# A change to a kernel

A Trainium2 kernel in Tile for eight cores. Each change is traced through the code before it is run; then its result is given, and at the end why.

## The inputs

From the reference program:

~~~python
D_MODEL = 1024
BATCH = 1
SEQ = 1024
DEPTH = 1
GRID_W = 64
CTX_LEN = 256
N_MIXERS = 2
N_HY_LAYERS = (DEPTH + N_MIXERS - 1) // N_MIXERS
N_ML_LAYERS = DEPTH // N_MIXERS
EPS = 1e-6
SHORT_W = 3
HY_EMB_BANDS = 16
HY_EMB_DIM = 1 + 2 * HY_EMB_BANDS
HY_FILTER_WIDTH = 64
HY_MAX_DECAY = math.log(1e-2) / 0.3
HY_MIN_DECAY = math.log(1e-2) / 1.5
ML_INNER = 2 * D_MODEL
ML_HEADS = 4
ML_HEAD_DIM = ML_INNER // ML_HEADS
ML_QKV_BLOCK = 4
ML_N_BLOCKS = ML_INNER // ML_QKV_BLOCK
ML_CHUNK = 128
ML_NORM_EPS = 1e-5
FFN_HIDDEN = 2816
kernel_name = 'hyena_mlstm_prefix_dit'
~~~

The reference program's inputs, by name, type and shape, before any split over the cores:

~~~text
x: bfloat16 [1, 1024, 1024]
c: bfloat16 [1, 1024]
ctx: bfloat16 [1, 256, 1024]
c_ctx: bfloat16 [1024]
mod_w: bfloat16 [1, 1024, 6144]
mod_b: bfloat16 [1, 6144]
norm_g: bfloat16 [1, 2, 1024]
final_g: bfloat16 [1024]
hy_w_in: bfloat16 [1, 1024, 3072]
hy_b_in: bfloat16 [1, 3072]
hy_sc_w: bfloat16 [1, 3, 3072]
hy_sc_b: bfloat16 [1, 3072]
hy_f_w1: bfloat16 [1, 33, 64]
hy_f_b1: bfloat16 [1, 64]
hy_f_w2: bfloat16 [1, 64, 64]
hy_f_b2: bfloat16 [1, 64]
hy_f_w3: bfloat16 [1, 64, 64]
hy_f_b3: bfloat16 [1, 64]
hy_f_wout: bfloat16 [1, 64, 2048]
hy_freq: bfloat16 [1, 64]
hy_bias: bfloat16 [1, 1024]
hy_w_out: bfloat16 [1, 1024, 1024]
hy_b_out: bfloat16 [1, 1024]
ml_w_in: bfloat16 [0, 1024, 4096]
ml_conv_w: bfloat16 [0, 3, 2048]
ml_conv_b: bfloat16 [0, 2048]
ml_wq: bfloat16 [0, 512, 4, 4]
ml_wk: bfloat16 [0, 512, 4, 4]
ml_wv: bfloat16 [0, 512, 4, 4]
ml_w_gate: bfloat16 [0, 6144, 16]
ml_b_gate: bfloat16 [0, 16]
ml_norm_w: bfloat16 [0, 2048]
ml_skip: bfloat16 [0, 2048]
ml_w_down: bfloat16 [0, 2048, 1024]
ffn_w_up: bfloat16 [1, 1024, 5632]
ffn_conv_w: bfloat16 [1, 3, 3, 2816]
ffn_conv_b: bfloat16 [1, 2816]
ffn_w_down: bfloat16 [1, 2816, 1024]
~~~

## The kernel

This version passes the check below.

~~~python
import math
import ml_dtypes
import numpy as np
import concourse.bass as bass
from concourse import mybir
BF = mybir.dt.bfloat16
F32 = mybir.dt.float32
ACT = mybir.ActivationFunctionType
ALU = mybir.AluOpType
G8 = [list(range(8))]
S8 = ("core_a", "core_b", "hbm")
CB = [(0, 128), (128, 128), (256, 96)]
H = math.sqrt(0.5)
EPS = 1e-6
SYNC = mybir.DependencyInfo(mybir.DependencyClass.Sync, mybir.DependencyReason.DATA)
def input_shard_spec():
    return {
        "x": (None, S8, None),
        "c": (None, S8),
        "mod_w": (None, S8, None),
        "hy_bias": (None, S8),
        "ffn_conv_w": (None, None, None, S8),
        "ffn_conv_b": (None, S8),
    }
def _bf(a):
    return np.ascontiguousarray(np.asarray(a, dtype=np.float32).astype(ml_dtypes.bfloat16))
def _dft_tables():
    j = np.arange(256)
    p = np.arange(128)
    ks = [8 * p, 4 + 8 * p] + [k1 + 8 * (p + 128 * hb) for k1 in (1, 2, 3) for hb in range(2)]
    ks = np.stack(ks)
    th = 2 * np.pi * ((j[:, None, None] * ks[None]) % 2048) / 2048
    c, s = np.cos(th), np.sin(th)
    s[:, 0, 0] = (-1.0) ** j
    w = np.full((8, 128), 2 / 2048.0)
    w[0, 0] = 1 / 2048.0
    ic = np.transpose(c, (1, 2, 0)) * w[:, :, None]
    isn = np.transpose(s, (1, 2, 0)) * w[:, :, None]
    tf = np.stack([c, s], axis=1).reshape(2, 128, 2, 8, 128).transpose(1, 0, 2, 3, 4)
    ti = np.stack([isn, ic], axis=2).transpose(1, 0, 2, 3)
    return _bf(tf), _bf(ti)
def _pos():
    L = 1024
    t = np.linspace(0.0, 1.0, L, dtype=np.float32)[:, None]
    w = (2.0 * math.pi * np.arange(L, dtype=np.float32)[:, None] / L).astype(np.float32)
    bands = np.linspace(1e-4, 15, 16, dtype=np.float32)[None, :]
    pos = np.concatenate([t, np.cos(bands * w), -np.sin(bands * w)], axis=-1).astype(np.float32)
    mx, mn = math.log(1e-2) / 0.3, math.log(1e-2) / 1.5
    deltas = np.linspace(mn, mx, 1024, dtype=np.float32)
    dec = np.exp(-t * np.abs(deltas)[None, :])
    dec = dec.reshape(8, 128, 8, 128).transpose(2, 1, 0, 3)
    return np.ascontiguousarray(pos.T.reshape(33, 8, 128).transpose(1, 0, 2)), _bf(dec)
def kernel(tc, ins, outs):
    nc = tc.nc
    ins = {k: v[:] for k, v in ins.items()}
    tf_np, ti_np = _dft_tables()
    pos_np, dec_np = _pos()
    eye = np.eye(128, dtype=np.float32)
    eyes_np = _bf(np.stack([eye, -eye, H * eye, -H * eye], axis=1))
    tf_d = nc.inline_tensor(tf_np, name="c_tf")
    ti_d = nc.inline_tensor(ti_np, name="c_ti")
    tin_d = nc.inline_tensor(np.ascontiguousarray(-ti_np[:, 2:8, 0, :]), name="c_tin")
    tfn_d = nc.inline_tensor(np.ascontiguousarray(-tf_np[:, :, 1, 2:8, :]), name="c_tfn")
    pos_d = nc.inline_tensor(pos_np, name="c_pos")
    dec_d = nc.inline_tensor(dec_np, name="c_dec")
    eyes_d = nc.inline_tensor(eyes_np, name="c_eyes")
    from contextlib import ExitStack
    with ExitStack() as es:
        P = es.enter_context(tc.sbuf_pool(name="main", bufs=1))
        PS = es.enter_context(tc.psum_pool(name="ps", bufs=1))
        def sb(shape, dt, name, tag=None):
            return P.tile(shape, dt, name=name, tag=tag or name)
        def psb(name="mm", bufs=7):
            return PS.tile([128, 512], F32, name=name, tag=name, bufs=bufs)
        def pst():
            return PS.tile([128, 512], BF, name="tr", tag="mm", bufs=7)
        def after(inst, earlier):
            tc.add_manual_dep(inst.ins, earlier.ins.name, SYNC, reason="load order")
        bulk = []
        def ld(out, in_, dep=None, dist=3):
            i = nc.sync.dma_start(out=out, in_=in_)
            if len(bulk) >= dist:
                after(i, bulk[-dist])
            if dep is not None:
                after(i, dep)
            bulk.append(i)
            return i
        crow = sb([1, 128], BF, "crow")
        nc.sync.dma_start(out=crow[:], in_=ins["c"])
        eyes = sb([128, 4, 128], BF, "eyes")
        nc.sync.dma_start(out=eyes[:, 0, :], in_=eyes_d[:, 0, :])
        ident, nident, hident, nhident = (eyes[:, i, :] for i in range(4))
        xo = sb([128, 1024], BF, "xo")
        nc.sync.dma_start(out=xo[:], in_=ins["x"][0])
        mw1 = sb([128, 16, 128], BF, "mw1")
        nc.sync.dma_start(out=mw1[:], in_=ins["mod_w"][0][:, 0:2048].rearrange("p (j n) -> p j n", n=128))
        rt = sb([128, 128], BF, "rt")
        nc.vector.memset(rt[:], 0.0)
        def row(r0, ap, eng=None):
            (eng or nc.gpsimd).dma_start(out=rt[r0:r0 + ap.shape[0], 0:ap.shape[1]], in_=ap)
        fr4 = sb([4, 64], BF, "fr4")
        for i, n in enumerate(("hy_f_b1", "hy_f_b2", "hy_f_b3", "hy_freq")):
            nc.gpsimd.dma_start(out=fr4[i:i + 1, :], in_=ins[n])
        fw1b = sb([33, 64], BF, "fw1b")
        nc.sync.dma_start(out=fw1b[:], in_=ins["hy_f_w1"][0])
        fw23b = sb([64, 2, 64], BF, "fw23b")
        nc.sync.dma_start(out=fw23b[:, 0, :], in_=ins["hy_f_w2"][0])
        nc.sync.dma_start(out=fw23b[:, 1, :], in_=ins["hy_f_w3"][0])
        pid = nc.sync.partition_id()
        def own(n):
            return bass.ds(pid * n, n)
        post = sb([33, 128], F32, "post")
        nc.sync.dma_start(out=post[:], in_=pos_d[:, :, :][bass.ds(pid, 1)].rearrange("o a b -> (o a) b"))
        win = sb([128, 8, 3, 128], BF, "win")
        winv = ins["hy_w_in"][0].rearrange("(k p) (s n) -> p k s n", p=128, s=3)
        def ld_win(s, dep=None):
            ld(win[:, :, s, :], winv[:, :, s, own(128)], dep=dep)
        ld_win(1)
        ld_win(2)
        rtb = sb([16, 128], BF, "rtb")
        nc.vector.memset(rtb[:], 0.0)
        rt2 = sb([48, 128], BF, "rt2")
        nc.vector.memset(rt2[:], 0.0)
        def rowd(r0, n, ap):
            nc.sync.dma_start(out=rtb[r0:r0 + n, :], in_=ap)
        rowd(0, 3, ins["hy_b_in"][0].rearrange("(k n) -> k n", k=3)[:, own(128)])
        rowd(3, 9, ins["hy_sc_w"][0].rearrange("s (k n) -> (s k) n", k=3)[:, own(128)])
        nc.sync.dma_start(out=rtb[15:16, :], in_=ins["hy_bias"])
        rowd(12, 3, ins["hy_sc_b"][0].rearrange("(k n) -> k n", k=3)[:, own(128)])
        row(8, ins["norm_g"].rearrange("o i (k p) -> (o i k) p", p=128))
        row(32, ins["mod_b"].rearrange("o (k p) -> (o k) p", p=128))
        dmy = sb([128, 4], F32, "dmy")
        nc.vector.memset(dmy[:], 1.0)
        epsc = sb([128, 1], F32, "epsc")
        nc.vector.memset(epsc[:], EPS)
        def warm(func, src):
            nc.scalar.activation(dmy[0:1, 1:2], src, func, scale=0.0, bias=dmy[0:1, 0:1])
        warm(ACT.Silu, dmy[0:1, 0:1])
        ones = sb([128, 128], BF, "ones")
        nc.vector.memset(ones[:], 1.0)
        negh = sb([128, 1], F32, "negh")
        nc.vector.memset(negh[:], -0.5)
        srow = sb([1, 128], BF, "srow")
        nc.scalar.activation(srow[:], crow[:], ACT.Silu)
        pt0 = psb()
        nc.tensor.matmul(pt0[:, 0:1], srow[:], ones[0:1, 0:1], start=True, stop=True)
        scT = sb([128, 1], BF, "scT")
        nc.vector.tensor_copy(scT[:], pt0[:, 0:1])
        def rsqrt(out, in_):
            nc.vector.tensor_scalar(out, in_, 1.0 / 1024, EPS, ALU.mult, ALU.add)
            nc.gpsimd.tensor_tensor(out, out, negh[:], ALU.pow)
        ss = sb([128, 2], F32, "ss")
        rst = sb([128, 1], F32, "rst")
        junk = sb([128, 2, 1024], BF, "junk")
        nc.scalar.activation(junk[:, 0, 0:512], xo[:, 0:512], ACT.Square, accum_out=ss[:, 0:1])
        nc.vector.scalar_tensor_tensor(out=junk[:, 1, 0:512], in0=xo[:, 512:1024], scalar=1.0, in1=xo[:, 512:1024], op0=ALU.mult, op1=ALU.mult, accum_out=ss[:, 1:2])
        nc.vector.tensor_tensor(rst[:], ss[:, 0:1], ss[:, 1:2], ALU.add)
        rsqrt(rst[:], rst[:])
        dgx = sb([128, 128], BF, "dgx")
        nc.vector.tensor_scalar(dgx[:], ident, rst[:], None, ALU.mult)
        uo = sb([128, 8, 128], BF, "uo")
        for h in range(2):
            ps = psb()
            for d in range(4):
                dd = 4 * h + d
                nc.tensor.matmul(ps[:, d * 128:(d + 1) * 128], xo[:, dd * 128:(dd + 1) * 128], dgx[:], start=True, stop=True)
            o = uo[:, 4 * h:4 * h + 4].rearrange("p d t -> p (d t)")
            if h == 0:
                nc.vector.tensor_copy(o, ps[:])
            else:
                ulast = nc.scalar.copy(o, ps[:])
        ug = [sb([128, 8, 4, 128], BF, f"ug{i}", f"xs{i}") for i in range(2)]
        m1g = sb([128, 8, 16], F32, "m1g")
        h3g = sb([64, 8, 128], BF, "h3g")
        ccm = tc.collective(replica_groups=G8, shared_outs=[t[:] for t in ug] + [m1g[:], h3g[:]], sems=4)
        cc = ccm.__enter__()
        def spin(n):
            ps = psb()
            for _ in range(n):
                nc.tensor.matmul(ps[:], ones[:], xo[:, 0:512], start=True, stop=True)
        pf = pst()
        nc.tensor.transpose(pf[0:64, 0:4], fr4[:], ident[0:4, 0:4])
        fp = sb([64, 4], F32, "fp")
        nc.vector.tensor_copy(fp[:], pf[0:64, 0:4])
        frs = sb([64, 4], F32, "frs")
        nc.vector.tensor_scalar(frs[:, 3:4], fp[:, 3:4], 1.0 / (2 * math.pi), None, ALU.mult)
        nc.vector.tensor_scalar(frs[:, 0:3], fp[:, 0:3], frs[:, 3:4], None, ALU.mult)
        fw1 = sb([33, 64], F32, "fw1")
        nc.vector.tensor_copy(fw1[:], fw1b[:])
        fw23 = sb([64, 2, 64], F32, "fw23")
        nc.vector.tensor_copy(fw23[:], fw23b[:])
        MAGIC = 12582912.0
        def mlp(l, hin):
            ps = psb()
            w = fw1[:] if l == 0 else fw23[:, l - 1, :]
            nc.tensor.matmul(ps[0:64, 0:128], w, hin[:], start=True, stop=True)
            u = sb([64, 128], F32, f"fu{l}")
            nc.vector.tensor_scalar(u[:], ps[0:64, 0:128], frs[:, 3:4], frs[:, l:l + 1], ALU.mult, ALU.add)
            rr = sb([64, 128], F32, f"frr{l}")
            nc.vector.tensor_scalar(rr[:], u[:], MAGIC, MAGIC, ALU.add, ALU.subtract)
            nc.vector.tensor_tensor(u[:], u[:], rr[:], ALU.subtract)
            hcur = sb([64, 128], F32 if l < 2 else BF, f"fh{l}")
            nc.scalar.activation(hcur[:], u[:], ACT.Sin, scale=6.283185)
            spin(4 if l else 3)
            return hcur
        pm1 = psb()
        for j in range(16):
            nc.tensor.matmul(pm1[:, j:j + 1], mw1[:, j, :], scT[:], start=True, stop=True)
        m1s = sb([128, 16], F32, "m1s")
        nc.vector.tensor_copy(m1s[:], pm1[:, 0:16])
        pta = sb([128, 80], F32, "pta")
        ptr0 = pst()
        nc.tensor.transpose(ptr0[:, 0:80], rt[0:80, :], ident[0:80, 0:80])
        nc.vector.tensor_copy(pta[:], ptr0[:, 0:80])
        hcur = mlp(0, post)
        cc.remote_dma_broadcast_einops(m1g[:], m1s[:], remote_sem=cc.sems[2], repeat="R p f -> S p R f")
        for i in range(2):
            cc.remote_dma_broadcast_einops(ug[i][:].rearrange("p r d t -> p r (d t)"), uo[:, 4 * i:4 * i + 4].rearrange("p d t -> p (d t)"), remote_sem=cc.sems[i], repeat="R p f -> S p R f")
        wo = sb([64, 2, 128], BF, "wo")
        ld(wo[:], ins["hy_f_wout"][0].rearrange("a (s n) -> a s n", s=2)[:, :, own(128)])
        dec = sb([128, 8, 128], BF, "dec")
        ld(dec[:], dec_d[:, :, :, :][bass.ds(pid, 1)].rearrange("o a b c -> (o a) b c"))
        ld_win(0)
        ld(eyes[:, 1:4, :], eyes_d[:, 1:4, :])
        tf = sb([128, 2, 2, 8, 128], BF, "tf")
        for jb in range(2):
            ld(tf[:, jb], tf_d[:, jb])
        tfn = sb([128, 2, 6, 128], BF, "tfn")
        ld(tfn[:], tfn_d[:, :, :, :])
        mw2 = [sb([128, 16, 128], BF, f"mw2{i}") for i in range(2)]
        for i in range(2):
            ld(mw2[i][:], ins["mod_w"][0][:, 2048 + 2048 * i:4096 + 2048 * i].rearrange("p (j n) -> p j n", n=128))
        ti = sb([128, 8, 2, 256], BF, "ti")
        ld(ti[:, 0:4], ti_d[:, 0:4])
        ld(ti[:, 4:8], ti_d[:, 4:8])
        tin = sb([128, 6, 256], BF, "tin")
        ld(tin[:], tin_d[:, :, :])
        wout = sb([128, 8, 1024], BF, "wout")
        wov = ins["hy_w_out"][0].rearrange("(k p) n -> p k n", p=128)
        for i in range(4):
            ld(wout[:, 2 * i:2 * i + 2], wov[:, 2 * i:2 * i + 2])
        wup = sb([128, 8, 2, 352], BF, "wup")
        wupv = ins["ffn_w_up"][0].rearrange("(k p) (s n) -> p k s n", p=128, s=2)
        for s in (1, 0):
            for kk in range(2):
                ld(wup[:, 4 * kk:4 * kk + 4, s, :], wupv[:, 4 * kk:4 * kk + 4, s, own(352)])
        fgbc = sb([128, 1024], BF, "fgbc")
        ld(fgbc[:], ins["final_g"].unsqueeze(0).broadcast_to([128, 1024]))
        cw = ins["ffn_conv_w"][0].rearrange("a b c -> (a b) c")
        for i, (c0, cn) in enumerate(CB):
            ld(rt2[9 * i:9 * i + 9, 0:cn], cw[:, c0:c0 + cn])
            ld(rt2[27 + i:28 + i, 0:cn], ins["ffn_conv_b"][:, c0:c0 + cn])
        ld(rt2[32:40, :], ins["hy_b_out"].rearrange("o (k p) -> (o k) p", p=128))
        wdn = []
        wdv = ins["ffn_w_down"][0].rearrange("(r n) d -> n r d", n=352)
        def load_wdn(i, tag, dep=None):
            c0, cn = CB[i]
            t = sb([128, 8, 1024], BF, f"wdn{i}", tag)
            for hh in range(4):
                ld(t[0:cn, 2 * hh:2 * hh + 2, :], wdv[c0:c0 + cn, 2 * hh:2 * hh + 2, :], dep=dep if hh == 0 else None)
            wdn.append(t)
        load_wdn(0, "wdn0")
        load_wdn(1, "wdn1")
        for i, t in ((2, m1g), (0, ug[0]), (1, ug[1])):
            cc.wait_inc(cc.sems[i], 16, acquire=[t[:]])
        hcur = mlp(1, hcur)
        mod1 = sb([128, 16], F32, "mod1")
        nc.vector.tensor_reduce(mod1[:], m1g[:].rearrange("p r j -> p j r"), mybir.AxisListType.X, ALU.add)
        nc.vector.tensor_tensor(mod1[:], mod1[:], pta[:, 32:48], ALU.add)
        A1 = sb([128, 8], F32, "A1")
        a1i = nc.vector.scalar_tensor_tensor(out=A1[:], in0=mod1[:, 8:16], scalar=1.0, in1=pta[:, 8:16], op0=ALU.add, op1=ALU.mult)
        sh1b = sb([128, 8], BF, "sh1b")
        nc.vector.tensor_copy(sh1b[:], mod1[:, 0:8])
        bin_ = sb([128, 3], F32, "bin")
        def fold(s):
            pb = psb()
            for k in range(8):
                nc.tensor.matmul(pb[:, 0:1], win[:, k, s, :], sh1b[:, k:k + 1], start=(k == 0), stop=(k == 7))
            nc.vector.tensor_tensor(bin_[:, s:s + 1], pb[:, 0:1], ptb[:, s:s + 1], ALU.add)
            for k in range(8):
                w = win[:, k, s, :]
                (nc.vector if s else nc.gpsimd).tensor_scalar(w, w, A1[:, k:k + 1], None, ALU.mult)
        ptb = sb([128, 16], F32, "ptb")
        ptr1 = pst()
        nc.tensor.transpose(ptr1[:, 0:16], rtb[:], ident[0:16, 0:16])
        nc.vector.tensor_copy(ptb[:], ptr1[:, 0:16])
        fold(1)
        hcur = mlp(2, hcur)
        cc.remote_dma_broadcast_einops(h3g[:], hcur[:], remote_sem=cc.sems[3], repeat="R p f -> S p R f")
        cc.wait_inc(cc.sems[3], 16, acquire=[h3g[:]])
        ccm.__exit__(None, None, None)
        dsc = sb([128, 9, 128], BF, "dsc")
        for i in range(9):
            after(nc.vector.tensor_scalar(dsc[:, i], ident, ptb[:, 3 + i:4 + i], None, ALU.mult), a1i)
        pp = sb([128, 3, 1026], BF, "pp")
        nc.gpsimd.memset(pp[:, :, 0:1], 0.0)
        nc.gpsimd.memset(pp[:, :, 1025:1026], 0.0)
        x0c = sb([128, 1024], BF, "x0c")
        x1c = sb([128, 1024], BF, "x1c")
        z = sb([128, 1024], BF, "z")
        def proj(s, ps, kk, qs=(0, 1), dep=None):
            for q in qs:
                for k in range(4 * kk, 4 * kk + 4):
                    i = nc.tensor.matmul(ps[q][:], win[:, k, s, :], ug[kk][:, 4 * q:4 * q + 4, k % 4, :], start=(k == 0), stop=(k == 7))
                    if dep is not None:
                        after(i, dep)
                if kk == 1:
                    nc.scalar.activation(pp[:, s, 1 + q * 512:1 + (q + 1) * 512], ps[q][:], ACT.Identity, bias=bin_[:, s:s + 1])
            return i
        def sconv(s):
            for q in range(2):
                ps = psb()
                for tap in range(3):
                    nc.tensor.matmul(ps[:], dsc[:, tap * 3 + s], pp[:, s, q * 512 + tap:q * 512 + tap + 512], start=(tap == 0), stop=(tap == 2))
                sl = slice(q * 512, (q + 1) * 512)
                if s == 2:
                    nc.vector.scalar_tensor_tensor(out=z[:, sl], in0=ps[:], scalar=ptb[:, 12 + s:13 + s], in1=x1c[:, sl], op0=ALU.add, op1=ALU.mult)
                else:
                    if s == 1:
                        nc.scalar.activation(x1c[:, sl], ps[:], ACT.Identity, bias=ptb[:, 13:14])
                    else:
                        nc.scalar.activation(x0c[:, sl], ps[:], ACT.Identity, bias=rinv[:, 1:2], scale=rinv[:, 0:1])
        pj = {s: [psb(), psb()] for s in (1, 2)}
        proj(1, pj[1], 0)
        fold(2)
        proj(1, pj[1], 1)
        proj(2, pj[2], 0)
        ff = sb([128, 2, 8, 128], BF, "ff")
        fabs = sb([128, 2, 8, 128], BF, "fabs")
        wof = wo[:].rearrange("p a b -> p (a b)")
        for b in range(0, 8, 2):
            ps = psb()
            for i in range(2):
                fflast = nc.tensor.matmul(ps[:, i * 256:(i + 1) * 256], h3g[:, b + i, :], wof, start=True, stop=True)
            pv = ps[:].rearrange("p (b a c) -> p a b c", b=2, a=2)
            nc.vector.tensor_tensor(ff[:, :, b:b + 2, :], pv, dec[:, b:b + 2, :].unsqueeze(1).broadcast_to([128, 2, 2, 128]), ALU.mult)
            if b == 0:
                nc.vector.memset(ff[0:1, 1, 0, :], 0.0)
        for i in range(2):
            nc.scalar.activation(fabs[:, i], ff[:, i], ACT.Abs)
        fold(0)
        proj(2, pj[2], 1, dep=fflast)
        eo = sb([128, 2, 4, 256], BF, "eo")
        f_ = ff[:, 0].rearrange("p (a j) c -> p a (j c)", a=4)
        g_ = ff[:, 1].rearrange("p (a j) c -> p a (j c)", a=4)
        nc.vector.tensor_tensor(eo[:, 0], f_, g_, ALU.add)
        nc.vector.tensor_tensor(eo[:, 1], f_, g_, ALU.subtract)
        kc = sb([128, 2, 2, 256], BF, "kc")
        kb = sb([128, 3, 2, 2, 256], BF, "kb")
        tmp = sb([128, 4, 2, 256], BF, "ktmp")
        z0, z1, z2, z3 = (eo[:, :, a] for a in range(4))
        s02, s13, hs, hd = (tmp[:, i] for i in range(4))
        tt = nc.vector.tensor_tensor
        tt(s02, z0, z2, ALU.add)
        tt(s13, z1, z3, ALU.add)
        tt(kc[:, 0], s02, s13, ALU.add)
        tt(kc[:, 1], s02, s13, ALU.subtract)
        tt(kb[:, 1, 0], z0, z2, ALU.subtract)
        tt(kb[:, 1, 1], z1, z3, ALU.subtract)
        nc.vector.tensor_scalar(hs, s13, H, None, ALU.mult)
        nc.vector.tensor_scalar(hd, kb[:, 1, 1], H, None, ALU.mult)
        tt(kb[:, 0, 0], z0, hd, ALU.add)
        tt(kb[:, 0, 1], z2, hs, ALU.add)
        tt(kb[:, 2, 0], z0, hd, ALU.subtract)
        tt(kb[:, 2, 1], hs, z2, ALU.subtract)
        sconv(1)
        sconv(2)
        pj0 = [psb(), psb()]
        proj(0, pj0, 0)
        proj(0, pj0, 1)
        psn = psb()
        for i in range(16):
            nc.tensor.matmul(psn[:, 0:1], fabs[:, i // 8, i % 8, :], ones[:, 0:1], start=(i == 0), stop=(i == 15))
        bnT = sb([128, 1], BF, "bnT")
        nc.vector.tensor_tensor(bnT[:], psn[:, 0:1], ptb[:, 15:16], ALU.mult)
        rinv = sb([128, 2], F32, "rinv")
        nc.vector.reciprocal(rinv[:, 0:1], psn[:, 0:1])
        nc.vector.tensor_tensor(rinv[:, 1:2], rinv[:, 0:1], ptb[:, 12:13], ALU.mult)
        psr = psb()
        nc.tensor.matmul(psr[0:1, 0:128], bnT[:], ident, start=True, stop=True)
        bnrm = sb([1, 128], BF, "bnrm")
        nc.vector.tensor_copy(bnrm[:], psr[0:1, 0:128])
        pm2 = psb()
        for j in range(32):
            nc.tensor.matmul(pm2[:, j:j + 1], mw2[j // 16][:, j % 16, :], scT[:], start=True, stop=True)
        m2s = sb([128, 32], F32, "m2s")
        nc.vector.tensor_copy(m2s[:], pm2[:, 0:32])
        m2g = sb([128, 8, 32], F32, "m2g")
        with tc.collective(replica_groups=G8, shared_outs=[m2g[:]], sems=1) as cc:
            cc.remote_dma_broadcast_einops(m2g[:], m2s[:], remote_sem=cc.sems[0], repeat="R p f -> S p R f")
            cc.wait_inc(cc.sems[0], 16, acquire=[m2g[:]])
        def dft(real, pair, nimag, rim, gi, extra=None):
            ps = psb()
            for bb in range(2):
                blk = 2 * gi + bb
                r = ps[:, bb * 256:bb * 256 + 128]
                i_ = ps[:, bb * 256 + 128:bb * 256 + 256]
                rl = [(tf[:, jb, 0, blk, :], real(0, bb, jb) if gi == 0 else pair(gi - 1, 0, jb)) for jb in range(2)]
                if gi == 0:
                    il = [(tf[:, jb, 1, blk, :], real(1, bb, jb)) for jb in range(2)]
                else:
                    rl += [(tfn[:, jb, blk - 2, :], nimag(gi - 1, jb)) for jb in range(2)]
                    il = [(tf[:, jb, 0, blk, :], pair(gi - 1, 1, jb)) for jb in range(2)]
                    il += [(tf[:, jb, 1, blk, :], rim(gi - 1, jb)) for jb in range(2)]
                if extra is not None:
                    rl.append(extra)
                for out, lst in ((r, rl), (i_, il)):
                    for n, (a, b) in enumerate(lst):
                        nc.tensor.matmul(out, a, b, start=(n == 0), stop=(n == len(lst) - 1))
            return ps
        KK = sb([128, 8, 2, 128], BF, "KK", "mw20")
        KD = sb([128, 128], BF, "KD")
        def half(ap, jb):
            return ap[:, jb * 128:(jb + 1) * 128]
        for gi in (0, 2, 1, 3):
            ps = dft(lambda w, cc_, jb: half(kc[:, cc_, w], jb), lambda c, i, jb: half(kb[:, c, i, i], jb), lambda c, jb: half(kb[:, c, 1, 0], jb), lambda c, jb: half(kb[:, c, 0, 1], jb), gi, (ones[0:1, :], bnrm[:]))
            nc.scalar.copy(KK[:, 2 * gi:2 * gi + 2].rearrange("p b s c -> p (b s c)"), ps[:])
            if gi == 0:
                psq = psb()
                for jb in range(2):
                    nc.tensor.matmul(psq[0:1, 0:128], tf[:, jb, 1, 0, 0:1], half(kc[:, 0, 0], jb), start=(jb == 0), stop=False)
                nc.tensor.matmul(psq[0:1, 0:128], ones[0:1, 0:1], bnrm[:], start=False, stop=True)
                nc.vector.tensor_copy(KD[:], KK[:, 0, 0, :])
                nc.vector.memset(KK[0:1, 0, 1, :], 0.0)
                nc.vector.tensor_copy(KD[0:1, :], psq[0:1, 0:128])
        zc = sb([128, 2, 2, 128], BF, "zc")
        zb = sb([128, 3, 2, 2, 128], BF, "zb")
        I, N, HI, NH = ident, nident, hident, nhident
        combos = [
            (zc[:], [{0: I, 1: I, 2: I, 3: I}, {0: I, 1: N, 2: I, 3: N}]),
            (zb[:, 1], [{0: I, 2: N}, {1: I, 3: N}]),
            (zb[:, 0], [{0: I, 1: HI, 3: NH}, {1: HI, 2: I, 3: HI}]),
            (zb[:, 2], [{0: I, 1: NH, 3: HI}, {1: HI, 2: N, 3: HI}]),
        ]
        for ci, (dst, rows) in enumerate(combos):
            ps = psb()
            for o, coef in enumerate(rows):
                for jb in range(2):
                    off = (o * 2 + jb) * 128
                    its = sorted(coef.items())
                    for n, (a, m) in enumerate(its):
                        t0 = a * 256 + jb * 128
                        nc.tensor.matmul(ps[:, off:off + 128], z[:, t0:t0 + 128], m, start=(n == 0), stop=(n == len(its) - 1))
            if ci % 2 == 1:
                nc.vector.tensor_copy(dst.rearrange("p a b c -> p (a b c)"), ps[:])
            else:
                nc.scalar.copy(dst.rearrange("p a b c -> p (a b c)"), ps[:])
        Y = sb([128, 8, 2, 128], BF, "Y", "mw1")
        for gi in (0, 2, 1, 3):
            ps = dft(lambda w, cc_, jb: zc[:, cc_, jb, :], lambda c, i, jb: zb[:, c, i, jb, :], lambda c, jb: zb[:, c, 1, jb, :], lambda c, jb: zb[:, c, 0, jb, :], gi)
            Z = P.tile([128, 2, 2, 128], BF, name="Z", tag="Z", bufs=2)
            nc.scalar.copy(Z[:].rearrange("p a b c -> p (a b c)"), ps[:])
            m1 = P.tile([128, 2, 2, 128], BF, name="cm1", tag="cm1", bufs=2)
            m2 = P.tile([128, 2, 2, 128], BF, name="cm2", tag="cm2", bufs=2)
            sl = slice(2 * gi, 2 * gi + 2)
            k1b = KK[:, sl, 0, :].unsqueeze(2).broadcast_to([128, 2, 2, 128])
            k2b = KK[:, sl, 1, :].unsqueeze(2).broadcast_to([128, 2, 2, 128])
            nc.vector.tensor_tensor(m1[:], Z[:], k1b, ALU.mult)
            if gi == 0:
                nc.vector.tensor_tensor(m1[:, 0, 1, :], Z[:, 0, 1, :], KD[:], ALU.mult)
            nc.vector.tensor_tensor(m2[:], Z[:], k2b, ALU.mult)
            nc.vector.tensor_tensor(Y[:, sl, 0, :], m1[:, :, 0, :], m2[:, :, 1, :], ALU.subtract)
            nc.vector.tensor_tensor(Y[:, sl, 1, :], m1[:, :, 1, :], m2[:, :, 0, :], ALU.add)
        sconv(0)
        gsb = sb([128, 4, 2, 256], BF, "gsb", "junk")
        for gi, slot in ((0, 0), (2, 1), (1, 2), (3, 3)):
            ps = psb()
            if gi == 0:
                for blk in range(2):
                    o = ps[:, blk * 256:(blk + 1) * 256]
                    nc.tensor.matmul(o, Y[:, blk, 0, :], ti[:, blk, 1, :], start=True, stop=False)
                    nc.tensor.matmul(o, Y[:, blk, 1, :], ti[:, blk, 0, :], start=False, stop=True)
            else:
                gc, gs = ps[:, 0:256], ps[:, 256:512]
                for n, blk in enumerate((2 * gi, 2 * gi + 1)):
                    nc.tensor.matmul(gc, Y[:, blk, 0, :], ti[:, blk, 1, :], start=(n == 0), stop=False)
                    nc.tensor.matmul(gc, Y[:, blk, 1, :], ti[:, blk, 0, :], start=False, stop=(n == 1))
                for n, blk in enumerate((2 * gi, 2 * gi + 1)):
                    nc.tensor.matmul(gs, Y[:, blk, 0, :], tin[:, blk - 2, :], start=(n == 0), stop=False)
                    nc.tensor.matmul(gs, Y[:, blk, 1, :], ti[:, blk, 1, :], start=False, stop=(n == 1))
            nc.scalar.copy(gsb[:, slot].rearrange("p a b -> p (a b)"), ps[:])
        spin(14)
        ve = nc.vector
        uv = sb([128, 2, 256], BF, "uv")
        ve.tensor_tensor(uv[:, 0], gsb[:, 0, 0], gsb[:, 0, 1], ALU.add)
        ve.tensor_tensor(uv[:, 1], gsb[:, 0, 0], gsb[:, 0, 1], ALU.subtract)
        eA = sb([128, 2, 256], BF, "eA")
        eB = sb([128, 2, 256], BF, "eB")
        ve.tensor_tensor(eA[:], uv[:], gsb[:, 1], ALU.add)
        ve.tensor_tensor(eB[:], uv[:], gsb[:, 1], ALU.subtract)
        pr = sb([128, 2, 256], BF, "pr")
        qt = sb([128, 2, 256], BF, "qt")
        ve.tensor_tensor(pr[:], gsb[:, 2], gsb[:, 3], ALU.add)
        ve.tensor_tensor(qt[:], gsb[:, 2], gsb[:, 3], ALU.subtract)
        yb = sb([128, 4, 256], BF, "yb", "z")
        ml = sb([128, 2, 256], BF, "ml")
        ve.tensor_tensor(yb[:, 0], eA[:, 0], pr[:, 0], ALU.add)
        ve.tensor_tensor(yb[:, 2], eB[:, 0], qt[:, 1], ALU.add)
        ve.tensor_tensor(ml[:, 0], pr[:, 1], qt[:, 0], ALU.add)
        ve.tensor_tensor(ml[:, 1], pr[:, 1], qt[:, 0], ALU.subtract)
        ve.scalar_tensor_tensor(out=yb[:, 1], in0=ml[:, 0], scalar=H, in1=eA[:, 1], op0=ALU.mult, op1=ALU.add)
        ve.scalar_tensor_tensor(out=yb[:, 3], in0=ml[:, 1], scalar=H, in1=eB[:, 1], op0=ALU.mult, op1=ALU.add)
        qq = sb([128, 1024], BF, "qq", "x1c")
        ve.tensor_tensor(qq[:], yb[:].rearrange("p a b -> p (a b)"), x0c[:], ALU.mult)
        qg = sb([128, 8, 128], BF, "qg")
        with tc.collective(replica_groups=G8, shared_outs=[qg[:]], sems=1) as cc:
            cc.remote_dma_broadcast_einops(qg[:], qq[:], remote_sem=cc.sems[0], rearrange="R p (S f) -> S p R f")
            cc.wait_inc(cc.sems[0], 16, acquire=[qg[:]])
        mod2 = sb([128, 32], F32, "mod2")
        nc.vector.tensor_reduce(mod2[:], m2g[:].rearrange("p r j -> p j r"), mybir.AxisListType.X, ALU.add)
        nc.vector.tensor_tensor(mod2[:], mod2[:], pta[:, 48:80], ALU.add)
        g1, sh2, g2 = mod2[:, 0:8], mod2[:, 8:16], mod2[:, 24:32]
        A2 = sb([128, 8], F32, "A2")
        nc.vector.scalar_tensor_tensor(out=A2[:], in0=mod2[:, 16:24], scalar=1.0, in1=pta[:, 16:24], op0=ALU.add, op1=ALU.mult)
        ptc = sb([128, 48], F32, "ptc")
        ptr = pst()
        nc.tensor.transpose(ptr[:, 0:48], rt2[0:48, :], ident[0:48, 0:48])
        nc.vector.tensor_copy(ptc[:], ptr[:, 0:48])
        gb = sb([128, 8], F32, "gb")
        nc.vector.tensor_tensor(gb[:], g1, ptc[:, 32:40], ALU.mult)
        xT = sb([128, 8, 128], F32, "xT", "ff")
        for d in range(8):
            ptx = pst()
            nc.tensor.transpose(ptx[:, 0:128], xo[:, d * 128:(d + 1) * 128], ident)
            nc.scalar.activation(xT[:, d], ptx[:, 0:128], ACT.Identity, bias=gb[:, d:d + 1])
        dcw = sb([128, 27, 128], BF, "dcw", "pp")
        x1T = sb([128, 8, 128], F32, "x1T", "fabs")
        sq = sb([128, 8, 128], BF, "sq", "dec")
        pss = PS.tile([128, 512], F32, name="acc", tag="acc", bufs=1)
        for d in range(8):
            ps = psb()
            for r in range(8):
                nc.tensor.matmul(ps[:, 0:128], wout[:, r, d * 128:(d + 1) * 128], qg[:, r, :], start=(r == 0), stop=(r == 7))
            nc.vector.scalar_tensor_tensor(out=x1T[:, d], in0=ps[:, 0:128], scalar=g1[:, d:d + 1], in1=xT[:, d], op0=ALU.mult, op1=ALU.add)
            nc.scalar.activation(sq[:, d], x1T[:, d], ACT.Square)
        for d in range(8):
            nc.tensor.matmul(pss[:, 0:128], ones[:], sq[:, d], start=(d == 0), stop=(d == 7))
        rs2 = sb([128, 128], F32, "rs2")
        ln2 = sb([128, 128], F32, "ln2")
        nc.scalar.activation(ln2[:], pss[:, 0:128], ACT.Ln, scale=1.0 / 1024, bias=epsc[:])
        nc.scalar.activation(rs2[:], ln2[:], ACT.Exp, scale=-0.5)
        warm(ACT.Silu, rs2[0:1, 0:1])
        u2 = sb([128, 8, 128], BF, "u2", "uo")
        for d in range(8):
            t = P.tile([128, 128], F32, name="u2t", tag="u2t", bufs=3)
            nc.vector.scalar_tensor_tensor(out=t[:], in0=x1T[:, d], scalar=A2[:, d:d + 1], in1=rs2[:], op0=ALU.mult, op1=ALU.mult)
            nc.scalar.activation(u2[:, d], t[:], ACT.Identity, bias=sh2[:, d:d + 1])
        u2g = [sb([128, 8, 4, 128], BF, f"u2g{i}", f"xs{i}") for i in range(2)]
        with tc.collective(replica_groups=G8, shared_outs=[t[:] for t in u2g], sems=2) as cc:
            for i in range(2):
                cc.remote_dma_broadcast_einops(u2g[i][:].rearrange("p r d t -> p r (d t)"), u2[:, 4 * i:4 * i + 4].rearrange("p d t -> p (d t)"), remote_sem=cc.sems[i], repeat="R p f -> S p R f")
            for i in range(2):
                cc.wait_inc(cc.sems[i], 16, acquire=[u2g[i][:]])
        gpad = sb([128, 3, 18, 66], BF, "gpad", "tf")
        nc.gpsimd.memset(gpad[:], 0.0)
        sg = sb([128, 3, 1024], BF, "sg", "win")
        hid = sb([128, 3, 1024], BF, "hid", "kb")
        nc.gpsimd.memset(hid[96:128, 2, :], 0.0)
        hg = sb([128, 3, 8, 128], BF, "hg", "ti")
        PE_TAPS = [(0, 1), (0, 1, 2), (0, 1, 2, 3)]
        for c in range(3):
            for tap in PE_TAPS[c]:
                i = 9 * c + tap
                nc.vector.tensor_scalar(dcw[:, i], ident, ptc[:, i:i + 1], None, ALU.mult)
        def up(ps, s, c, q, kk):
            c0, cn = CB[c]
            for k in range(4 * kk, 4 * kk + 4):
                i = nc.tensor.matmul(ps[0:cn, :], wup[:, k, s, c0:c0 + cn], u2g[kk][:, 4 * q:4 * q + 4, k % 4, :], start=(k == 0), stop=(k == 7))
            return i
        gps = {}
        for c in range(3):
            for q in range(2):
                gps[c, q] = psb()
                first = up(gps[c, q], 1, c, q, 0)
                if c == 0 and q == 0:
                    load_wdn(2, "wout", first)
        for c in range(3):
            cn = CB[c][1]
            for q in range(2):
                up(gps[c, q], 1, c, q, 1)
                nc.scalar.copy(gpad[0:cn, c, 1 + 8 * q:9 + 8 * q, 1:65], gps[c, q][0:cn, :].rearrange("p (r x) -> p r x", x=64))
        def conv_gate(c):
            cn = CB[c][1]
            acc = sb([128, 1024], F32, f"cacc{c}", ("mw1", "junk", "ktmp")[c])
            rest = [t for t in range(9) if t not in PE_TAPS[c]]
            def win_(tap, r0, nr):
                dy, dx = tap // 3, tap % 3
                return gpad[0:cn, c, r0 + dy:r0 + dy + nr, dx:dx + 64]
            for q in range(2):
                ps = psb()
                for n, tap in enumerate(PE_TAPS[c]):
                    nc.tensor.matmul(ps[0:cn, :], dcw[0:cn, 9 * c + tap, 0:cn], win_(tap, 8 * q, 8), start=(n == 0), stop=(n == len(PE_TAPS[c]) - 1))
                nc.vector.scalar_tensor_tensor(out=acc[0:cn, q * 512:(q + 1) * 512].rearrange("p (r x) -> p r x", x=64), in0=win_(rest[0], 8 * q, 8), scalar=ptc[0:cn, 9 * c + rest[0]:9 * c + rest[0] + 1], in1=ps[0:cn, :].rearrange("p (r x) -> p r x", x=64), op0=ALU.mult, op1=ALU.add)
            av = acc[0:cn, :].rearrange("p (r x) -> p r x", x=64)
            for tap in rest[1:]:
                nc.vector.scalar_tensor_tensor(out=av, in0=win_(tap, 0, 16), scalar=ptc[0:cn, 9 * c + tap:9 * c + tap + 1], in1=av, op0=ALU.mult, op1=ALU.add)
            last = nc.scalar.activation(sg[0:cn, c, :], acc[0:cn, :], ACT.Silu, bias=ptc[0:cn, 27 + c:28 + c])
            for q in range(2):
                ps = psb()
                for kk in range(2):
                    up(ps, 0, c, q, kk)
                nc.vector.tensor_tensor(hid[0:cn, c, q * 512:(q + 1) * 512], ps[0:cn, :], sg[0:cn, c, q * 512:(q + 1) * 512], ALU.mult)
            with tc.collective(replica_groups=G8, shared_outs=[hg[:, c]], sems=1) as cc:
                cc.remote_dma_broadcast_einops(hg[:, c], hid[:, c], remote_sem=cc.sems[0], rearrange="R p (S f) -> S p R f")
                cc.wait_inc(cc.sems[0], 16, acquire=[hg[:, c]])
        for c in range(3):
            conv_gate(c)
        x1 = sb([128, 1024], F32, "x1", "mw20")
        identf = sb([128, 128], F32, "identf")
        nc.gpsimd.tensor_copy(identf[:], ident)
        g2bc = sb([128, 1024], F32, "g2bc", "eo")
        for d in range(8):
            ps = psb()
            nc.tensor.transpose(ps[:, 0:128], x1T[:, d], identf[:])
            nc.scalar.copy(x1[:, d * 128:(d + 1) * 128], ps[:, 0:128])
            dg = P.tile([128, 128], BF, name="dg2", tag="dg2", bufs=2)
            nc.gpsimd.tensor_scalar(dg[:], ident, g2[:, d:d + 1], None, ALU.mult)
            ps = psb()
            nc.tensor.matmul(ps[:, 0:128], ones[:], dg[:], start=True, stop=True)
            nc.scalar.copy(g2bc[:, d * 128:(d + 1) * 128], ps[:, 0:128])
        pd = [psb(), psb()]
        def down(c, hh):
            cn = CB[c][1]
            for r in range(8):
                nc.tensor.matmul(pd[hh][:], hg[0:cn, c, r, :], wdn[c][0:cn, r, hh * 512:(hh + 1) * 512], start=(c == 0 and r == 0), stop=(c == 2 and r == 7))
        for c in range(3):
            for hh in range(2):
                down(c, hh)
        x2 = sb([128, 1024], F32, "x2", "mw21")
        jk = sb([128, 1024], BF, "jk", "x0c")
        sf = sb([128, 2], F32, "sf")
        for hh in range(2):
            sl = slice(hh * 512, (hh + 1) * 512)
            nc.vector.tensor_tensor(x2[:, sl], pd[hh][:], g2bc[:, sl], ALU.mult)
            nc.vector.tensor_tensor(x2[:, sl], x2[:, sl], x1[:, sl], ALU.add)
            nc.scalar.activation(jk[:, sl], x2[:, sl], ACT.Square, accum_out=sf[:, hh:hh + 1])
        rs3 = sb([128, 1], F32, "rs3")
        nc.vector.tensor_tensor(rs3[:], sf[:, 0:1], sf[:, 1:2], ALU.add)
        rsqrt(rs3[:], rs3[:])
        oo = sb([128, 1024], BF, "oo")
        nc.vector.scalar_tensor_tensor(out=oo[:], in0=x2[:], scalar=rs3[:], in1=fgbc[:], op0=ALU.mult, op1=ALU.mult)
        og = sb([128, 8, 1024], BF, "og", "wdn0")
        with tc.collective(replica_groups=G8, shared_outs=[og[:]], sems=1) as cc:
            cc.remote_dma_broadcast_einops(og[:], oo[:], remote_sem=cc.sems[0], repeat="R p f -> S p R f")
            cc.wait_inc(cc.sems[0], 16, acquire=[og[:]])
        nc.sync.dma_start(out=outs[0][0].rearrange("(r p) d -> p r d", p=128), in_=og[:])
~~~

## The check

Each version is built for the chip and then run in the instruction-level simulator with its race detector on. The run must end, and the outputs must be finite and agree with the reference within bounds. A version can fail by a data race, a semaphore race, a deadlock, NaN or inf, wrong values, a read of memory that it has not written, or a refusal by the build. The simulator fills memory that was never written with NaN and refuses most reads of bytes that still belong to an earlier tile. Tile gives a tile its slot at its first write; tiles of one tag take their slots in the order in which the code first writes them, while other ready work may be reordered; a deadlock over slots is found when the kernel is built.

## Change 1, to the kernel above

~~~diff
--- before.py
+++ after.py
@@ -246,11 +246,6 @@
                 ld(wup[:, 4 * kk:4 * kk + 4, s, :], wupv[:, 4 * kk:4 * kk + 4, s, own(352)])
         fgbc = sb([128, 1024], BF, "fgbc")
         ld(fgbc[:], ins["final_g"].unsqueeze(0).broadcast_to([128, 1024]))
-        cw = ins["ffn_conv_w"][0].rearrange("a b c -> (a b) c")
-        for i, (c0, cn) in enumerate(CB):
-            ld(rt2[9 * i:9 * i + 9, 0:cn], cw[:, c0:c0 + cn])
-            ld(rt2[27 + i:28 + i, 0:cn], ins["ffn_conv_b"][:, c0:c0 + cn])
-        ld(rt2[32:40, :], ins["hy_b_out"].rearrange("o (k p) -> (o k) p", p=128))
         wdn = []
         wdv = ins["ffn_w_down"][0].rearrange("(r n) d -> n r d", n=352)
         def load_wdn(i, tag, dep=None):
@@ -289,6 +284,11 @@
         cc.remote_dma_broadcast_einops(h3g[:], hcur[:], remote_sem=cc.sems[3], repeat="R p f -> S p R f")
         cc.wait_inc(cc.sems[3], 16, acquire=[h3g[:]])
         ccm.__exit__(None, None, None)
+        cw = ins["ffn_conv_w"][0].rearrange("a b c -> (a b) c")
+        for i, (c0, cn) in enumerate(CB):
+            nc.gpsimd.dma_start(out=rt2[9 * i:9 * i + 9, 0:cn], in_=cw[:, c0:c0 + cn])
+            nc.gpsimd.dma_start(out=rt2[27 + i:28 + i, 0:cn], in_=ins["ffn_conv_b"][:, c0:c0 + cn])
+        nc.gpsimd.dma_start(out=rt2[32:40, :], in_=ins["hy_b_out"].rearrange("o (k p) -> (o k) p", p=128))
         dsc = sb([128, 9, 128], BF, "dsc")
         for i in range(9):
             after(nc.vector.tensor_scalar(dsc[:, i], ident, ptb[:, 3 + i:4 + i], None, ALU.mult), a1i)
@@ -365,9 +365,6 @@
         tt(kb[:, 2, 1], hs, z2, ALU.subtract)
         sconv(1)
         sconv(2)
-        pj0 = [psb(), psb()]
-        proj(0, pj0, 0)
-        proj(0, pj0, 1)
         psn = psb()
         for i in range(16):
             nc.tensor.matmul(psn[:, 0:1], fabs[:, i // 8, i % 8, :], ones[:, 0:1], start=(i == 0), stop=(i == 15))
@@ -380,6 +377,9 @@
         nc.tensor.matmul(psr[0:1, 0:128], bnT[:], ident, start=True, stop=True)
         bnrm = sb([1, 128], BF, "bnrm")
         nc.vector.tensor_copy(bnrm[:], psr[0:1, 0:128])
+        pj0 = [psb(), psb()]
+        proj(0, pj0, 0)
+        proj(0, pj0, 1)
         pm2 = psb()
         for j in range(32):
             nc.tensor.matmul(pm2[:, j:j + 1], mw2[j // 16][:, j % 16, :], scT[:], start=True, stop=True)
@@ -408,6 +408,28 @@
                     for n, (a, b) in enumerate(lst):
                         nc.tensor.matmul(out, a, b, start=(n == 0), stop=(n == len(lst) - 1))
             return ps
+        zc = sb([128, 2, 2, 128], BF, "zc")
+        zb = sb([128, 3, 2, 2, 128], BF, "zb")
+        I, N, HI, NH = ident, nident, hident, nhident
+        combos = [
+            (zc[:], [{0: I, 1: I, 2: I, 3: I}, {0: I, 1: N, 2: I, 3: N}]),
+            (zb[:, 1], [{0: I, 2: N}, {1: I, 3: N}]),
+            (zb[:, 0], [{0: I, 1: HI, 3: NH}, {1: HI, 2: I, 3: HI}]),
+            (zb[:, 2], [{0: I, 1: NH, 3: HI}, {1: HI, 2: N, 3: HI}]),
+        ]
+        for ci, (dst, rows) in enumerate(combos):
+            ps = psb()
+            for o, coef in enumerate(rows):
+                for jb in range(2):
+                    off = (o * 2 + jb) * 128
+                    its = sorted(coef.items())
+                    for n, (a, m) in enumerate(its):
+                        t0 = a * 256 + jb * 128
+                        nc.tensor.matmul(ps[:, off:off + 128], z[:, t0:t0 + 128], m, start=(n == 0), stop=(n == len(its) - 1))
+            if ci % 2 == 1:
+                nc.vector.tensor_copy(dst.rearrange("p a b c -> p (a b c)"), ps[:])
+            else:
+                nc.scalar.copy(dst.rearrange("p a b c -> p (a b c)"), ps[:])
         KK = sb([128, 8, 2, 128], BF, "KK", "mw20")
         KD = sb([128, 128], BF, "KD")
         def half(ap, jb):
@@ -423,28 +445,6 @@
                 nc.vector.tensor_copy(KD[:], KK[:, 0, 0, :])
                 nc.vector.memset(KK[0:1, 0, 1, :], 0.0)
                 nc.vector.tensor_copy(KD[0:1, :], psq[0:1, 0:128])
-        zc = sb([128, 2, 2, 128], BF, "zc")
-        zb = sb([128, 3, 2, 2, 128], BF, "zb")
-        I, N, HI, NH = ident, nident, hident, nhident
-        combos = [
-            (zc[:], [{0: I, 1: I, 2: I, 3: I}, {0: I, 1: N, 2: I, 3: N}]),
-            (zb[:, 1], [{0: I, 2: N}, {1: I, 3: N}]),
-            (zb[:, 0], [{0: I, 1: HI, 3: NH}, {1: HI, 2: I, 3: HI}]),
-            (zb[:, 2], [{0: I, 1: NH, 3: HI}, {1: HI, 2: N, 3: HI}]),
-        ]
-        for ci, (dst, rows) in enumerate(combos):
-            ps = psb()
-            for o, coef in enumerate(rows):
-                for jb in range(2):
-                    off = (o * 2 + jb) * 128
-                    its = sorted(coef.items())
-                    for n, (a, m) in enumerate(its):
-                        t0 = a * 256 + jb * 128
-                        nc.tensor.matmul(ps[:, off:off + 128], z[:, t0:t0 + 128], m, start=(n == 0), stop=(n == len(its) - 1))
-            if ci % 2 == 1:
-                nc.vector.tensor_copy(dst.rearrange("p a b c -> p (a b c)"), ps[:])
-            else:
-                nc.scalar.copy(dst.rearrange("p a b c -> p (a b c)"), ps[:])
         Y = sb([128, 8, 2, 128], BF, "Y", "mw1")
         for gi in (0, 2, 1, 3):
             ps = dft(lambda w, cc_, jb: zc[:, cc_, jb, :], lambda c, i, jb: zb[:, c, i, jb, :], lambda c, jb: zb[:, c, 1, jb, :], lambda c, jb: zb[:, c, 0, jb, :], gi)
@@ -479,6 +479,22 @@
                     nc.tensor.matmul(gs, Y[:, blk, 0, :], tin[:, blk - 2, :], start=(n == 0), stop=False)
                     nc.tensor.matmul(gs, Y[:, blk, 1, :], ti[:, blk, 1, :], start=False, stop=(n == 1))
             nc.scalar.copy(gsb[:, slot].rearrange("p a b -> p (a b)"), ps[:])
+        mod2 = sb([128, 32], F32, "mod2")
+        nc.vector.tensor_reduce(mod2[:], m2g[:].rearrange("p r j -> p j r"), mybir.AxisListType.X, ALU.add)
+        nc.vector.tensor_tensor(mod2[:], mod2[:], pta[:, 48:80], ALU.add)
+        g1, sh2, g2 = mod2[:, 0:8], mod2[:, 8:16], mod2[:, 24:32]
+        A2 = sb([128, 8], F32, "A2")
+        nc.vector.scalar_tensor_tensor(out=A2[:], in0=mod2[:, 16:24], scalar=1.0, in1=pta[:, 16:24], op0=ALU.add, op1=ALU.mult)
+        sh2b = sb([128, 8], BF, "sh2b")
+        nc.vector.tensor_copy(sh2b[:], sh2)
+        pbu = psb()
+        for s in range(2):
+            for c, (c0, cn) in enumerate(CB):
+                for k in range(8):
+                    nc.tensor.matmul(pbu[0:cn, 3 * s + c:3 * s + c + 1], wup[:, k, s, c0:c0 + cn], sh2b[:, k:k + 1], start=(k == 0), stop=(k == 7))
+        bup = sb([128, 6], F32, "bup")
+        for c, (c0, cn) in enumerate(CB):
+            nc.scalar.copy(bup[0:cn, c::3], pbu[0:cn, c:6:3])
         spin(14)
         ve = nc.vector
         uv = sb([128, 2, 256], BF, "uv")
@@ -506,12 +522,6 @@
         with tc.collective(replica_groups=G8, shared_outs=[qg[:]], sems=1) as cc:
             cc.remote_dma_broadcast_einops(qg[:], qq[:], remote_sem=cc.sems[0], rearrange="R p (S f) -> S p R f")
             cc.wait_inc(cc.sems[0], 16, acquire=[qg[:]])
-        mod2 = sb([128, 32], F32, "mod2")
-        nc.vector.tensor_reduce(mod2[:], m2g[:].rearrange("p r j -> p j r"), mybir.AxisListType.X, ALU.add)
-        nc.vector.tensor_tensor(mod2[:], mod2[:], pta[:, 48:80], ALU.add)
-        g1, sh2, g2 = mod2[:, 0:8], mod2[:, 8:16], mod2[:, 24:32]
-        A2 = sb([128, 8], F32, "A2")
-        nc.vector.scalar_tensor_tensor(out=A2[:], in0=mod2[:, 16:24], scalar=1.0, in1=pta[:, 16:24], op0=ALU.add, op1=ALU.mult)
         ptc = sb([128, 48], F32, "ptc")
         ptr = pst()
         nc.tensor.transpose(ptr[:, 0:48], rt2[0:48, :], ident[0:48, 0:48])
@@ -524,33 +534,42 @@
             nc.tensor.transpose(ptx[:, 0:128], xo[:, d * 128:(d + 1) * 128], ident)
             nc.scalar.activation(xT[:, d], ptx[:, 0:128], ACT.Identity, bias=gb[:, d:d + 1])
         dcw = sb([128, 27, 128], BF, "dcw", "pp")
+        for k in range(8):
+            nc.vector.tensor_scalar(wup[:, k], wup[:, k], A2[:, k:k + 1], None, ALU.mult)
         x1T = sb([128, 8, 128], F32, "x1T", "fabs")
+        x1b = sb([128, 8, 128], BF, "x1b", "uo")
         sq = sb([128, 8, 128], BF, "sq", "dec")
+        u2g = [sb([128, 8, 4, 128], BF, f"u2g{i}", f"xs{i}") for i in range(2)]
+        rsg = sb([128, 8, 128], BF, "rsg")
         pss = PS.tile([128, 512], F32, name="acc", tag="acc", bufs=1)
-        for d in range(8):
-            ps = psb()
-            for r in range(8):
-                nc.tensor.matmul(ps[:, 0:128], wout[:, r, d * 128:(d + 1) * 128], qg[:, r, :], start=(r == 0), stop=(r == 7))
-            nc.vector.scalar_tensor_tensor(out=x1T[:, d], in0=ps[:, 0:128], scalar=g1[:, d:d + 1], in1=xT[:, d], op0=ALU.mult, op1=ALU.add)
-            nc.scalar.activation(sq[:, d], x1T[:, d], ACT.Square)
-        for d in range(8):
-            nc.tensor.matmul(pss[:, 0:128], ones[:], sq[:, d], start=(d == 0), stop=(d == 7))
-        rs2 = sb([128, 128], F32, "rs2")
-        ln2 = sb([128, 128], F32, "ln2")
-        nc.scalar.activation(ln2[:], pss[:, 0:128], ACT.Ln, scale=1.0 / 1024, bias=epsc[:])
-        nc.scalar.activation(rs2[:], ln2[:], ACT.Exp, scale=-0.5)
-        warm(ACT.Silu, rs2[0:1, 0:1])
-        u2 = sb([128, 8, 128], BF, "u2", "uo")
-        for d in range(8):
-            t = P.tile([128, 128], F32, name="u2t", tag="u2t", bufs=3)
-            nc.vector.scalar_tensor_tensor(out=t[:], in0=x1T[:, d], scalar=A2[:, d:d + 1], in1=rs2[:], op0=ALU.mult, op1=ALU.mult)
-            nc.scalar.activation(u2[:, d], t[:], ACT.Identity, bias=sh2[:, d:d + 1])
-        u2g = [sb([128, 8, 4, 128], BF, f"u2g{i}", f"xs{i}") for i in range(2)]
-        with tc.collective(replica_groups=G8, shared_outs=[t[:] for t in u2g], sems=2) as cc:
-            for i in range(2):
-                cc.remote_dma_broadcast_einops(u2g[i][:].rearrange("p r d t -> p r (d t)"), u2[:, 4 * i:4 * i + 4].rearrange("p d t -> p (d t)"), remote_sem=cc.sems[i], repeat="R p f -> S p R f")
-            for i in range(2):
-                cc.wait_inc(cc.sems[i], 16, acquire=[u2g[i][:]])
+        with tc.collective(replica_groups=G8, shared_outs=[t[:] for t in u2g] + [rsg[:]], sems=3) as cc:
+            for d in range(8):
+                ps = psb()
+                for r in range(8):
+                    nc.tensor.matmul(ps[:, 0:128], wout[:, r, d * 128:(d + 1) * 128], qg[:, r, :], start=(r == 0), stop=(r == 7))
+                nc.vector.scalar_tensor_tensor(out=x1T[:, d], in0=ps[:, 0:128], scalar=g1[:, d:d + 1], in1=xT[:, d], op0=ALU.mult, op1=ALU.add)
+                nc.scalar.copy(x1b[:, d], x1T[:, d])
+                nc.scalar.activation(sq[:, d], x1T[:, d], ACT.Square)
+                if d % 4 == 3:
+                    i = d // 4
+                    cc.remote_dma_broadcast_einops(u2g[i][:].rearrange("p r d t -> p r (d t)"), x1b[:, 4 * i:4 * i + 4].rearrange("p d t -> p (d t)"), remote_sem=cc.sems[i], repeat="R p f -> S p R f")
+            for d in range(8):
+                nc.tensor.matmul(pss[:, 0:1], sq[:, d], ones[:, 0:1], start=(d == 0), stop=(d == 7))
+            rs2 = sb([128, 1], F32, "rs2")
+            rsqrt(rs2[:], pss[:, 0:1])
+            dgr = sb([128, 128], BF, "dgr")
+            nc.vector.tensor_scalar(dgr[:], ident, rs2[:], None, ALU.mult)
+            ps = psb()
+            nc.tensor.matmul(ps[:, 0:128], ones[:], dgr[:], start=True, stop=True)
+            rsb = sb([128, 128], BF, "rsb")
+            nc.vector.tensor_copy(rsb[:], ps[:, 0:128])
+            cc.remote_dma_broadcast_einops(rsg[:], rsb[:], remote_sem=cc.sems[2], repeat="R p f -> S p R f")
+            for i, t in enumerate((*u2g, rsg)):
+                cc.wait_inc(cc.sems[i], 16, acquire=[t[:]])
+        spin(20)
+        for k in range(8):
+            t = u2g[k // 4][:, :, k % 4, :]
+            nc.vector.tensor_tensor(t, t, rsg[:], ALU.mult)
         gpad = sb([128, 3, 18, 66], BF, "gpad", "tf")
         nc.gpsimd.memset(gpad[:], 0.0)
         sg = sb([128, 3, 1024], BF, "sg", "win")
@@ -567,18 +586,21 @@
             for k in range(4 * kk, 4 * kk + 4):
                 i = nc.tensor.matmul(ps[0:cn, :], wup[:, k, s, c0:c0 + cn], u2g[kk][:, 4 * q:4 * q + 4, k % 4, :], start=(k == 0), stop=(k == 7))
             return i
-        gps = {}
-        for c in range(3):
-            for q in range(2):
-                gps[c, q] = psb()
-                first = up(gps[c, q], 1, c, q, 0)
-                if c == 0 and q == 0:
-                    load_wdn(2, "wout", first)
+        gps = {(c, q): psb() for c in range(3) for q in range(2)}
+        def upk(c, q, k):
+            c0, cn = CB[c]
+            return nc.tensor.matmul(gps[c, q][0:cn, :], wup[:, k, 1, c0:c0 + cn], u2g[k // 4][:, 4 * q:4 * q + 4, k % 4, :], start=(k == 0), stop=(k == 7))
+        for k in range(4):
+            for c in range(3):
+                for q in range(2):
+                    first = upk(c, q, k)
+        load_wdn(2, "wout", first)
         for c in range(3):
             cn = CB[c][1]
             for q in range(2):
-                up(gps[c, q], 1, c, q, 1)
-                nc.scalar.copy(gpad[0:cn, c, 1 + 8 * q:9 + 8 * q, 1:65], gps[c, q][0:cn, :].rearrange("p (r x) -> p r x", x=64))
+                for k in range(4, 8):
+                    upk(c, q, k)
+                nc.scalar.activation(gpad[0:cn, c, 1 + 8 * q:9 + 8 * q, 1:65], gps[c, q][0:cn, :].rearrange("p (r x) -> p r x", x=64), ACT.Identity, bias=bup[0:cn, 3 + c:4 + c])
         def conv_gate(c):
             cn = CB[c][1]
             acc = sb([128, 1024], F32, f"cacc{c}", ("mw1", "junk", "ktmp")[c])
@@ -599,7 +621,7 @@
                 ps = psb()
                 for kk in range(2):
                     up(ps, 0, c, q, kk)
-                nc.vector.tensor_tensor(hid[0:cn, c, q * 512:(q + 1) * 512], ps[0:cn, :], sg[0:cn, c, q * 512:(q + 1) * 512], ALU.mult)
+                nc.vector.scalar_tensor_tensor(out=hid[0:cn, c, q * 512:(q + 1) * 512], in0=ps[0:cn, :], scalar=bup[0:cn, c:c + 1], in1=sg[0:cn, c, q * 512:(q + 1) * 512], op0=ALU.add, op1=ALU.mult)
             with tc.collective(replica_groups=G8, shared_outs=[hg[:, c]], sems=1) as cc:
                 cc.remote_dma_broadcast_einops(hg[:, c], hid[:, c], remote_sem=cc.sems[0], rearrange="R p (S f) -> S p R f")
                 cc.wait_inc(cc.sems[0], 16, acquire=[hg[:, c]])
~~~

### Trace

1. The hunks, in order.
   - The seven `rt2` loads leave the `ld` chain and become `nc.gpsimd.dma_start` after `ccm.__exit__`.
   - `pj0` and `proj(0, …)` move behind the `psn`/`psr` block (tag `mm`, seven banks).
   - The `zc`/`zb` combos move ahead of the `KK` loop.
   - `mod2`, `A2` and `g1` move ahead of `spin(14)`. New there are `sh2b`, `pbu` (one `mm` bank, columns 0–5) and `bup` [128,6].
   - `wup` is scaled in place by `A2`.
   - `x1b` (tag `uo`) and `rsg` are new. One collective with three semaphores sends raw x1 in two halves plus the rsqrt row. `u2`, `ln2` and `u2t` go. `u2g` is multiplied by `rsg`.
   - The gate projection runs its first four k k-outer over six banks, and its copy takes bias `bup[…, 3+c]`. The value path adds `bup[…, c]`.

2. `rt2`. The memset `nc.vector.memset(rt2[:], 0.0)` still precedes the loads. Rows are 0–8, 9–17 and 18–26 for taps, 27–29 for biases, 32–39 for `hy_b_out`. Rows 30, 31 and 40–47 and the tails past 96 columns stay zero. The reader is `nc.tensor.transpose(ptr[:, 0:48], rt2[0:48, :], …)`, later in the code and on the same tile, so the tracked dependencies order it. Source and destination are both bf16 and GpSimd may issue plain DMAs. The later `ld` calls only lose some links: wdn0's first load now chains to `bulk[-3]`, an existing entry.

3. `pj0`. Does anything read `pp[:, 0]` before it is written? `sconv(0)` stands after the Y loop, and `proj(0, pj0, 1)` is still ahead of it. `rinv` is also written before `sconv(0)`. For banks, `pj[1]` and `pj[2]` are evacuated at `kk == 1`. `psn` frees after its two vector readers and `psr` after `bnrm`. Then `pj0` takes two of seven. Neither `psn`, `psr` nor `pj0` needs a later tile to be freed, so this move forms no slot cycle.

4. The combos. They read `z`, finished by `sconv(2)`, and the four `eyes` planes, loaded by `ld(eyes[:, 1:4, :], …)`. `zc` and `zb` have their own tags. `KK` still follows the `pm2` matmuls that read `mw2[0]`, so tag `mw20` passes on in order. Each combo group starts and stops before the next begins in its bank.

5. `pbu`. The column is `3*s+c`; the first trip is s=0, c=0, k=0 into column 0 over 128 partitions, the last s=1, c=2, k=7 into column 5 over 96. Could a later `start` spoil an earlier column? The Trainium skill's PSUM page says a first matmul clears written bits over the bank for its quadrants, not data, and each column's eight matmuls finish issuing before the next starts. Columns 0–4 keep their sums. The copies `bup[0:cn, c::3]` from `pbu[0:cn, c:6:3]` take columns c and c+3; for c=2 only 96 partitions, all written. Every reader of `bup` slices `0:cn`. The bank dependency between TensorE and ScalarE is tracked on one tile.

6. Is `wup` raw when `pbu` reads it? The scaling `nc.vector.tensor_scalar(wup[:, k], wup[:, k], A2[:, k:k + 1], …)` is later in the code, so write-after-read on the tile holds it behind the `pbu` matmuls. All eight k and both s are scaled, once each. Input and output are the same region exactly, so the split-port hazard of partial overlap does not arise. `m2g`, read by the moved `mod2`, was acquired before the DFT.

7. Algebra. The old input was x1·A2·rs + sh2. Now W'=A2·W, acting on x1·rs, plus Wᵀ·sh2 in `bup`. The gate bias goes only into `gpad[0:cn, c, 1+8q:9+8q, 1:65]`, so the padding stays 0, as a convolution over the biased gate needs. For the value path, `(ps + bup) * sg` has s=0 in column c. The signs and halves agree.

8. The row statistic. `nc.tensor.matmul(pss[:, 0:1], sq[:, d], ones[:, 0:1], …)` gives one sum per token, d=0..7, over all 1024 features. `rsqrt(rs2[:], pss[:, 0:1])` reads PSUM on VectorE only; the GpSimd `pow` reads `rs2` and `negh` in SBUF, which is legal. `ones`ᵀ·diag(rs2) puts rs2[t] in every partition, and `rsb` is [128,128]. The broadcast pattern `R p f -> S p R f` fits `rsg` [128,8,128]. The extra bf16 roundings of x1, rs and their product resemble those on the first norm's path.

9. The collective. Sems 0 and 1 carry the u2g halves, sent at d=3 and d=7; sem 2 carries `rsg`. The wait loop `enumerate((*u2g, rsg))` gives each its own semaphore and 16. The first send reads `x1b[:, 0:4]`, while the later trips write columns 4–7, so nothing overlaps. Can the wait for sem 2 overtake this core's own send? Both name `rsg`, so the tile's access order keeps the send first; the send's data come from local `pss`, TensorE, VectorE and GpSimd work that none of the waits feeds. Entry needs tags `xs0`/`xs1` free; `ug` was last read by `proj(0, pj0, 1)`, long before. `x1b` needs `uo` free, and its only late reader was the first broadcast.

10. Scaling `u2g`. `u2g[k // 4][:, :, k % 4, :]` is [128,8,128], like `rsg`; k=0, 4 and 7 give (0,0), (1,0) and (1,3), matching d = 4·i + k%4 at the sender. Each core alters its own copy after the acquire, and peers write it once.

11. Gate loop. The tiles are first written at k=0 in order (0,0)…(2,1), the order of their creation: six banks, with `spin(20)`'s bank the seventh. `start` falls at k=0 and `stop` at k=7 in separate banks. `load_wdn(2, "wout", first)` now waits on k=3, c=2, q=1; the out-projection reads of `wout` precede it and feed `x1T`. No wait turns back on it.

12. Space. The large tags sum to about 209,230 bytes before, against about 212,800 usable. Removed: `rs2` 512, `ln2` 512, `u2t` 1536 = 2560. Added: `rsg` 2048, `dgr` 256, `rsb` 256, and `sh2b`, `bup`, `rs2` padded to 32 each = 2656. Growth is 96 bytes, giving about 209,330, so roughly 3.5 KB remain. Tags `uo`, `fabs` and `dec` receive tiles of equal size.

13. Weighing. No fault followed from any printed line. The riskiest new access is the in-place scaling of `wup` after `pbu` read it raw, closed by the code order of the `pbu` matmuls before `wup[:, k], wup[:, k]` on one tracked tile. Next is compute inside the open collective, a form the `ccm` block already shows; its builder lines are not printed. The forecast is that the run ends with agreeing values.

Verdict before the run: it passes the check (chance of passing: 84 in 100).

### Result

The version passed the check.

## Why change 1 passed

A near version read memory that it had not written, or went out of bounds:

~~~text
concourse.bass_interp.WorkerFailure: Worker process crashed during simulation: 1 (exit code 1), 2 (exit code 1), 3 (exit code 1), 4 (exit code 1), 5 (exit code 1), 6 (exit code 1), 7 (exit code 1), 8 (exit code 1)
Worker 1 raised RuntimeError: Attempt to read data for psum tensor mm_868 (id: 53) accessed memory that's potentially conflicting with
- mm_789 (line 74, id: 46)
(The other workers' errors are in this exception's `raised`, and on stderr.)
~~~

From that version to this one:

~~~diff
--- before.py
+++ after.py
@@ -494,5 +494,6 @@
                     nc.tensor.matmul(pbu[0:cn, 3 * s + c:3 * s + c + 1], wup[:, k, s, c0:c0 + cn], sh2b[:, k:k + 1], start=(k == 0), stop=(k == 7))
         bup = sb([128, 6], F32, "bup")
-        nc.scalar.copy(bup[:], pbu[:, 0:6])
+        for c, (c0, cn) in enumerate(CB):
+            nc.scalar.copy(bup[0:cn, c::3], pbu[0:cn, c:6:3])
         spin(14)
         ve = nc.vector
~~~

The place most likely to break is the evacuation of `pbu`. The matmuls write `pbu[0:cn, 3 * s + c:3 * s + c + 1]`, and for `c == 2` the value of `cn` is 96. Columns 2 and 5 of that bank therefore hold this tile's data only in partitions 0 to 95.

This version copies per block: `nc.scalar.copy(bup[0:cn, c::3], pbu[0:cn, c:6:3])`. Columns c and c+3 are read over exactly the `cn` partitions that the matmuls wrote, and every reader of `bup` also slices `0:cn`.

The near version copied `nc.scalar.copy(bup[:], pbu[:, 0:6])`, which is all 128 partitions of all six columns. Partitions 96 to 127 of columns 2 and 5 were never written under `pbu`. They still belonged to an earlier tile of the rotating `mm` banks. The message says so: a read for psum tensor `mm_868` hit memory "potentially conflicting with" `mm_789`. It names no instruction, but the copy is the only line that differs, so `mm_868` is very likely `pbu`.

The deciding rule is the checker's, stated with the task and shown by the message: most reads of bytes that still belong to an earlier tile are refused, a copy's such as this one among them.

On a chip. No chip run of this version is shown, and a pass in the simulator leaves that open.

The trace in hindsight. Step 5 decided it: "for c=2 only 96 partitions, all written", with the readers of `bup` sliced to `0:cn`.

Step 13 ranked the in-place scaling of `wup` as the riskiest access; the near version's run shows that the riskier one was the `pbu` copy, which step 5 had closed.

Two steps hold a slip that does not touch the verdict. Step 4 says that `ld(eyes[:, 1:4, :], …)` loads the four `eyes` planes; it loads three, and plane 0 comes from the earlier `nc.sync.dma_start(out=eyes[:, 0, :], …)`. Step 9 says that access order on `rsg` keeps the send ahead of the wait; `cc.wait_inc` as used here only declares the coming count and runs nothing, so it cannot overtake a send, and this core's later accesses to the acquired tiles wait. Step 12's base of "about 209,230" is given without its addends, though the growth of 96 bytes recounts (2656 − 2560). Step 13 notes that the collective's builder lines are not printed.

The pass settles, for build and simulator, the space, the sends inside the open collective and the six gate banks beside `spin(20)`.

To carry over. When a PSUM tile gathers columns from blocks of unequal height, check that the copy out reads, for each column, only the partitions that block's matmuls wrote.
